# A change to a kernel

A Trainium2 kernel in raw Bass. Each change is traced through the code before it is run; then its result is given, and at the end why.

## The inputs

From the reference program:

~~~python
D_MODEL = 1024
BATCH = 1
SEQ = 512
DEPTH = 2
CTX_LEN = 256
GRID_W = 64
HA = 8
DH_A = 64
DV_A = 2 * DH_A
D_A = HA * DV_A
ROPE_BASE = 10000.0
Q_BLOCK = 128
F_GROUPS = 4
F_GROUP_W = 128
D_F = F_GROUPS * F_GROUP_W
HC = 8
HS_C = 64
D_C = HC * HS_C
LORA_W = 64
LORA_A = 64
LORA_G = 128
D_CS = 2 * D_C + 2 * LORA_W + 2 * LORA_A
D_CO = D_C + LORA_G
N_BRANCH = 3
D_FF = 2816
CONV_W = 3
LN_EPS = 1e-5
GN_EPS = HS_C * 1e-5
HEAD_NORM_EPS = 1e-5
IN_GROUPS = (('q', HA * 2 * DH_A), ('k', HA * 2 * DH_A), ('v', D_A), ('f', D_F),
             ('cs', D_CS), ('co', D_CO), ('gate', N_BRANCH * D_MODEL))
D_IN = 2 * HA * 2 * DH_A + D_A + D_F + D_CS + D_CO + N_BRANCH * D_MODEL
kernel_name = 'hybrid_diffattn_fnet_rwkv7_prefix_block'
_drawn_inputs = setup_inputs
def setup_inputs(seed: int = 0) -> dict:
    key = jax.random.key(seed)
    ks = iter(jax.random.split(key, 40))
    f32 = jnp.float32
    L, D = DEPTH, D_MODEL
    beta = (8.0 * DEPTH) ** -0.25
    def nrm(shape, scale):
        return scale * jax.random.normal(next(ks), shape, f32)
    def unif(shape, lo, hi):
        return jax.random.uniform(next(ks), shape, f32, lo, hi)
    return {
        'x': nrm((BATCH, SEQ, D), 1.0),
        'c': nrm((BATCH, D), 1.0),
        'ctx': nrm((BATCH, CTX_LEN, D), 1.0),
        'c_ctx': nrm((D,), 1.0),
        'ada_w': nrm((L, D, 6 * D), 0.5 * D ** -0.5),
        'ada_b': nrm((L, 6 * D), 0.01),
        'w_in': nrm((L, D, D_IN), D ** -0.5),
        'lam_qk': nrm((L, 4, DH_A), 0.1),
        'subln_g': 1.0 + nrm((L, DV_A), 0.02),
        'tshift_mu': unif((L, 2, D_CS + D_CO), 0.0, 0.5),
        'rw_w0': unif((L, 2, D_C), -5.0, 0.0),
        'rw_w2': nrm((L, 2, LORA_W, D_C), 0.5 * LORA_W ** -0.5),
        'rw_a0': nrm((L, 2, D_C), 0.5),
        'rw_a2': nrm((L, 2, LORA_A, D_C), 0.5 * LORA_A ** -0.5),
        'rw_g2': nrm((L, LORA_G, D_C), LORA_G ** -0.5),
        'rw_kk': 1.0 + nrm((L, D_C), 0.1),
        'rw_ka': 1.0 + nrm((L, D_C), 0.1),
        'rw_rk': nrm((L, HC, HS_C), 0.1),
        'rw_lnw': 1.0 + nrm((L, D_C), 0.02),
        'rw_lnb': nrm((L, D_C), 0.02),
        'w_pa': nrm((L, D_A, D), D_A ** -0.5),
        'w_pf': nrm((L, D_F, D), D_F ** -0.5),
        'w_pc': nrm((L, D_C, D), D_C ** -0.5),
        'w_o': nrm((L, D, D), beta * D ** -0.5),
        'ln1_g': 1.0 + nrm((L, D), 0.02),
        'ln1_b': nrm((L, D), 0.02),
        'ffn_up': nrm((L, D, 2 * D_FF), D ** -0.5),
        'ffn_conv': nrm((L, CONV_W, D_FF), CONV_W ** -0.5),
        'ffn_conv_b': nrm((L, D_FF), 0.02),
        'ffn_down': nrm((L, D_FF, D), beta * D_FF ** -0.5),
        'ln2_g': 1.0 + nrm((L, D), 0.02),
        'ln2_b': nrm((L, D), 0.02),
    }
def setup_inputs(seed=0):
    import zlib
    import numpy as np
    out = dict(_drawn_inputs(seed))
    spreads = {}
    factors = {'ctx': 3.386,
     'ada_b': 8.0,
     'lam_qk': 8.0,
     'subln_g': 43.045,
     'rw_w2': 8.0,
     'rw_a0': 6.398,
     'rw_a2': 7.756,
     'rw_kk': 8.0,
     'rw_ka': 6.442,
     'rw_rk': 3.454,
     'rw_lnw': 64.0,
     'rw_lnb': 52.939,
     'ffn_conv_b': 21.412}
    for name, (base, spread) in spreads.items():
        noise = np.random.default_rng([zlib.crc32(name.encode()), seed]).standard_normal(out[name].shape)
        drawn = base * np.exp(spread * noise) if base else spread * noise
        out[name] = __import__('jax').numpy.asarray(drawn.astype(out[name].dtype))
    for name, factor in factors.items():
        out[name] = (out[name] * factor).astype(out[name].dtype)
    return out
~~~

## The kernel

This version passes the check below. Parts that the changes do not touch are left out, as marked.

~~~python
import math
from contextlib import ExitStack, contextmanager
import numpy as np
import concourse.bass as bass
from concourse import mybir
F32 = mybir.dt.float32
I32 = mybir.dt.int32
F32R = mybir.dt.float32r
ALU = mybir.AluOpType
ACT = mybir.ActivationFunctionType
AX = mybir.AxisListType
P = 128
D_MODEL, SEQ, CTX_LEN, DEPTH, GRID_W = 1024, 512, 256, 2, 64
TOK = SEQ + CTX_LEN
KT = D_MODEL // P
LT, CT = SEQ // P, CTX_LEN // P
NT = LT + CT
HA, DH_A, DV = 8, 64, 128
# ... lines 19 to 45 left out
def tables():
# ... lines 47 to 62 left out
    tok = np.arange(SEQ)
# ... lines 64 to 71 left out
    for name, n in (("dft_lat", SEQ), ("dft_ctx", CTX_LEN)):
        k = np.arange(n)
        at = 2 * np.pi * (np.outer(k, k) % n) / n
        s = 1.0 / math.sqrt(n * F_GROUP_W)
        both = np.stack([np.cos(at) * s, -np.sin(at) * s])
# ... lines 77 to 79 left out
def stage(nc, done=None):
    sems = {}
    def sem(name):
        if name not in sems:
            sems[name] = nc.alloc_semaphore(nc.get_next_instruction_name() + "_" + name)
        return sems[name]
    with nc.Block(no_gpsimd_drain=True) as block:
        yield block, sem
    if sems:
        nc.clear_and_free_semaphores(list(sems.values()))
# ... lines 90 to 95 left out
def program(nc, A, out):
    with ExitStack() as top:
        def sb(scope, name, shape, dt=F32):
            return scope.enter_context(nc.sbuf_tensor(nc.get_next_instruction_name() + "_" + name, shape, dt))
        ps = top.enter_context(nc.psum_tensor("ps", [P, 4096], F32))
        bank = lambda b, n=512, o=0: ps[:, b * 512 + o:b * 512 + o + n]
# ... lines 102 to 134 left out
        def ada_copy(act, sem, u, b):
# ... lines 136 to 138 left out
            for j in range(4):
                m = act.activation(ada_row[32 * j:32 * j + 2, :], ps[32 * j:32 * j + 2, b * 512:(b + 1) * 512], ACT.Copy)
# ... lines 141 to 158 left out
        with ExitStack() as sc, stage(nc) as (block, sem):
# ... lines 160 to 183 left out
            def _(sp):
                for dst, at, n, src in row_src:
                    sp.dma_start(dst[at:at + n, :], src).then_inc(sem("rows_in"), 16)
                sp.dma_start(x[:, 0:LT, :], A["x"].rearrange("b (t p) d -> p (b t) d", p=P)).then_inc(sem("x_in"), 16)
                sp.dma_start(x[:, LT:NT, :], A["ctx"].rearrange("b (t p) d -> p (b t) d", p=P)).then_inc(sem("x_in"), 16)
# ... lines 189 to 217 left out
            def _(dve):
# ... lines 219 to 231 left out
                for l in range(DEPTH):
# ... lines 233 to 235 left out
                    dve.tensor_tensor(nlam[l][:, :], lexp[:, l, 1:2], lexp[:, l, 0:1], ALU.subtract).then_inc(sem("half"), 1)
                    dve.tensor_tensor(mu_own[l][:, :], a[:, PA["mu0"]:PA["mu0"] + 15], a[:, PA["mu1"]:PA["mu1"] + 15],
                                      ALU.add).then_inc(sem("half"), 1)
                    dve.wait_ge(sem("half"), 2 * l + 2)
# ... lines 240 to 242 left out
        def norm(l, i_shift, i_scale, nt, h):
            lat, ctx = LT, nt - LT
            n_tok = nt * P
            with ExitStack() as sc, stage(nc) as (block, sem):
# ... lines 247 to 285 left out
                def _(act):
                    act.wait_ge(sem("var"), 1)
                    act.activation(rs[:, 0:nt], rs[:, 0:nt], ACT.Sqrt).then_inc(sem("std"), 1)
                    for j in range(KT):
# ... lines 290 to 292 left out
                        for s, (at, n) in enumerate(BOTH if ctx else LAT):
                            m = act.activation(hf[:, j % 3, at:at + n], bank(2 * (j % 4), n, at), ACT.Identity, bias=sh(j, s), scale=sl(j, s))
# ... lines 295 to 310 left out
        def split_hi(act, sem, rings, n, kt=KT):
# ... lines 312 to 315 left out
            act.activation(rings[1][:, n % n_split, 0:kt, :], rings[0][:, n % n_raw, 0:kt, :], ACT.Copy).then_inc(sem("w_hi"), 1)
        def split_lo(eng, sem, rings, n, kt=KT):
# ... lines 318 to 321 left out
        def fm_product(pe, dst, w, a, ks, kt, widths):
            for k in ks:
                for i, (wi, ai) in enumerate(((0, 0), (0, 1), (1, 0))):
                    for at, n in widths:
                        m = pe.matmul(dst[:, at:at + n], w[wi][:, k, :], a[ai][:, k, at:at + n],
# ... lines 327 to 331 left out
        BOTH = ((0, SEQ), (SEQ, CTX_LEN))
        LAT = ((0, SEQ),)
        def rwkv_inputs(l, h, last):
            mains = (R_W, R_A, 0, 1, 2, 3, R_G, 10, 11, 12, 13, 4, 5, 6, 7)
            N = len(mains)
# ... lines 337 to 339 left out
            with ExitStack() as s2, stage(nc) as (block, sem):
# ... lines 341 to 357 left out
                width = lambda t: sum(w for _, w in seqs(t))
# ... lines 359 to 363 left out
                def _(sp):
# ... lines 365 to 373 left out
                    for n in range(N):
# ... lines 375 to 393 left out
                    if ada:
                        ada_load(sp, sem, ring, N, ada[N])
                    store(N - 3)
                    store_lora(6)
                    store(N - 2)
                    store_lora(7)
                    store(N - 1)
# ... lines 401 to 404 left out
                    for i in range(3):
                        sp.wait_ge(sem(f"rv_out{i}"), 16 * len(range(7 + (i - 7) % 3, N, 3)))
# ... lines 407 to 410 left out
                def _(pe):
                    def beside(p):
                        if p in LORA:
                            i = LORA[p]
                            which, t, (at, n) = i // 8, i // 2 % 4, BOTH[i % 2]
# ... lines 416 to 423 left out
                            for d in range(2):
                                r = slice(64 * d, 64 * d + 64)
                                m = pe.matmul(bank(4 + d, n), wl[which][r, t * P:(t + 1) * P], wa[r, which, at:at + n], start=True, stop=True)
                            m.then_inc(sem("lora_mm"), 1)
                        if p in SUMS:
# ... lines 429 to 432 left out
                            for at, n in BOTH:
                                m = pe.matmul(side[0:HC, at:at + n], hd[:, t, :], kk[:, t, at:at + n], start=t == 0, stop=t == CTILES - 1)
                            if t == CTILES - 1:
                                m.then_inc(sem("kk_ss"), 1)
                        if p in SPREAD:
# ... lines 438 to 442 left out
                            for at, n in BOTH:
                                m = pe.matmul(side[:, at:at + n], hdT[:, t, :], inv[:, at:at + n], start=True, stop=True)
                            m.then_inc(sem("spread"), 1)
                    for n in range(N):
# ... lines 447 to 457 left out
                    if ada:
                        ada_step(pe, sem, ring, N, 6)
                        ada_flip(pe, sem, 1, 7)
                    beside(2 * N)
                @block.scalar
                def _(act):
                    def beside(p):
                        if p in LORA:
                            i = LORA[p]
                            which, t, (at, n) = i // 8, i // 2 % 4, BOTH[i % 2]
# ... lines 468 to 470 left out
                            for d in range(2):
                                m = act.activation(lo[:, i // 2 % 2, d, at:at + n], bank(4 + d, n), ACT.Sigmoid,
# ... lines 473 to 478 left out
                    for n in range(N):
                        if n + 1 < N:
# ... lines 481 to 486 left out
                        act.activation(raw(n)[:, 0:w], p_of(n)[:, 0:w], ACT.Copy,
# ... lines 488 to 503 left out
                def _(pool):
                    for n in range(N):
                        split_lo(pool, sem, rings, n)
                @block.vector
                def _(dve):
# ... lines 509 to 511 left out
                    for n in range(N):
                        t = mains[n]
                        if n == N - 1:
                            normed(1)
                        dve.wait_ge(sem("own"), n + 1)
                        for i, (at, w) in enumerate(seqs(t)):
                            o, p = raw(n)[:, at:at + w], p_of(n)[:, at:at + w]
                            dve.scalar_tensor_tensor(o[:, 1:w], p[:, 0:w - 1], pa[l][:, PA["mu0"] + t:PA["mu0"] + t + 1],
                                                     o[:, 1:w], ALU.mult, ALU.add).then_inc(sem(f"prev{i}"), 1)
                        for i, (at, w) in enumerate(seqs(t)):
                            o, p = raw(n)[:, at:at + w], p_of(n)[:, at:at + w]
                            dve.wait_ge(sem(f"prev{i}"), n + 1 if i == 0 else sum(len(seqs(mains[j])) > 1 for j in range(n + 1)))
# ... lines 524 to 533 left out
                        if n == N - 2:
# ... lines 535 to 539 left out
        def rwkv_scan(l, s2, h, last):
# ... lines 541 to 563 left out
            at = [(SEQ, SEQ + P), (SEQ + P, SEQ)] + [(g * P, SEQ - P - g * P) for g in range(LT)]
            want = [not last] * CT + [True] * LT
            n_fm = [6 if w else 5 for w in want]
            n_pr = [6 if w else 4 for w in want]
            before = lambda n, g, d: 2 * sum(n[:g]) + d * n[g]
            y_before = lambda g: 2 * sum(want[:g])
# ... lines 570 to 575 left out
            ends = [sum(p <= s for p, _ in pieces) for s in range(len(slots))]
# ... lines 577 to 598 left out
            rows = lambda i: slice(64 * i, 64 * i + 64)
            side = lambda ap, n_lv, odd: ap.rearrange("p (n w b) -> p n w b", w=2, b=LEVELS[n_lv + 1])[:, :, odd, :]
            state_of = lambda g, q: S[(2 * g + q) % 3]
            with stage(nc) as (block, sem):
                @block.sync
                def _(sp):
# ... lines 605 to 607 left out
                    def inputs(g):
                        for d in range(2):
                            r = slice(at[g][d], at[g][d] + P)
                            raw_of = lambda i: raw_d[:, i:i + CTILES, r]
                            if g:
                                sp.wait_ge(sem("fm"), before(n_fm, g - 1, d) + n_fm[g - 1])
                                if want[g - 1]:
                                    sp.wait_ge(sem(f"rk_out{d}"), 16 * sum(want[:g]))
# ... lines 616 to 621 left out
                            if want[g]:
                                if sum(want[:g]) >= 2:
# ... lines 624 to 626 left out
                    def put_rk(g):
                        for d in range(2):
                            sp.wait_ge(sem("rk"), y_before(g) + d + 1)
                            sp.dma_start(rk_d[:, d, :, at[g][d]:at[g][d] + P], g3(rk[d][:, :])).then_inc(sem(f"rk_out{d}"), 16)
                    def put_y(g):
                        for d in range(2):
                            sp.wait_ge(sem("Ysum"), y_before(g) + d + 1)
                            sp.dma_start(y_d[:, d, :, at[g][d]:at[g][d] + P], g3(yo[d][:, :])).then_inc(sem(f"y_out{d}"), 16)
# ... lines 635 to 641 left out
                    for s, (j, _, widths) in enumerate(slots):
                        if s + 3 < len(slots):
                            load(s + 3)
                        w = sum(w for _, w in widths)
# ... lines 646 to 662 left out
                    for d in range(2):
                        sp.wait_ge(sem(f"y_out{d}"), 16 * sum(want))
                        sp.wait_ge(sem(f"rk_out{d}"), 16 * sum(want))
# ... lines 666 to 700 left out
                                pe.wait_ge(sem("S"), 2 * g)
# ... lines 702 to 806 left out
                            pe.wait_ge(sem("S"), 2 * g + q) if g or q else None
# ... lines 808 to 848 left out
                                    pe.wait_ge(sem("S"), 2 * g + 2)
# ... lines 850 to 868 left out
                def _(act):
                    def copy_pieces(g, *points):
                        for p in points:
                            for i, s, (c0, n_c), ks in parts[span[p, g][0]:span[p, g][1]]:
                                if ks[-1] == KT - 1:
# ... lines 874 to 876 left out
                                    act.activation(res[:, s % 2, c0:c0 + n_c], bank(6 + i % 2, n_c), ACT.Copy,
# ... lines 878 to 895 left out
                    for g in range(N_G):
                        for d in range(2):
                            for n_tm, (b, dst) in enumerate(((0, Kttm), (1, Btm), (2, Ktm), (3, Vtm))):
                                act.wait_ge(sem("tmm"), 8 * g + 4 * d + n_tm + 1)
                                act.activation(dst[d][:, :], bank(b), ACT.Copy).then_inc(sem("tm"), 1)
                            copy_pieces(g, f"prod{d}", f"turn{d}")
                        for n_lv in range(5):
                            for d in range(2):
# ... lines 904 to 906 left out
                                act.activation(side(Y[d][:, :], n_lv, d), side(bank(4 + d), n_lv, d), ACT.Copy).then_inc(sem(f"Y{d}"), 1)
# ... lines 908 to 910 left out
                        for d in range(2):
                            act.wait_ge(sem("MVmm"), 2 * g + d + 1)
                            act.activation(MV[d][:, :], bank(d), ACT.Copy).then_inc(sem("MV"), 1)
                        copy_pieces(g, "W1")
                        for d in range(2):
                            act.wait_ge(sem("W2mm"), 2 * g + d + 1)
                            for q in range(2):
                                r = rows(chunk_of(d, q))
                                act.activation(W2s[q][r, :], ps[r, (4 + d) * 512:(5 + d) * 512], ACT.Copy).then_inc(sem("W2"), 1)
# ... lines 920 to 922 left out
                        if want[g]:
                            for d in range(2):
# ... lines 925 to 927 left out
                                act.activation(yo[d][:, :], bank(4 + d), ACT.Copy).then_inc(sem("YR"), 1)
                        copy_pieces(g, "S1", "end")
                @block.vector
                def _(dve):
                    def sums(g, d):
                        n = 2 * g + d
                        rev = slice(None, None, -1) if d else slice(None)
# ... lines 935 to 954 left out
                    def scaled(g, d):
# ... lines 956 to 966 left out
                        if want[g]:
                            dve.wait_ge(sem("exp"), 4 * n + 4)
                            dve.wait_ge(sem(f"r{d}"), 16 * (sum(want[:g]) + 1))
# ... lines 970 to 982 left out
                    for g in range(N_G):
# ... lines 984 to 1030 left out
                        half = lambda b: ps[:, b * 512:(b + 2) * 512].rearrange("p (b c) -> p b c", b=2)[:, :, 0:256]
                        for q in range(2):
                            S_q, S_n = state_of(g, q), state_of(g, q + 1)
                            if q:
                                dve.wait_ge(sem("S"), 2 * g + q)
# ... lines 1036 to 1040 left out
                                    dve.wait_ge(sem("S"), 2 * g)
# ... lines 1042 to 1049 left out
                            dve.tensor_tensor(U[q][:, :].rearrange("p (b c) -> p b c", b=2), half(0),
# ... lines 1051 to 1054 left out
                            dve.tensor_tensor(s_n, s_n, half(2), ALU.add).then_inc(sem("S"), 1)
                            if q == 0 and g + 1 < N_G:
                                scaled(g + 1, 1)
                        if want_y:
                            for d in range(2):
# ... lines 1060 to 1062 left out
                                dve.tensor_tensor(y, y, half(2 * d).rearrange("p i (t c) -> p t i c", t=CTILES), ALU.add).then_inc(sem("Ysum"), 1)
        def rwkv_output(l, oc, last):
            seqs = LAT if last else BOTH
            n_tok = SEQ if last else TOK
            with ExitStack() as sc, stage(nc) as (block, sem):
# ... lines 1068 to 1085 left out
                def _(pool):
                    for t in range(CTILES):
                        pool.wait_ge(sem(f"in{t}"), 48)
                        pool.tensor_tensor(oc[:, t, 0:n_tok], yd[:, 0, t, 0:n_tok], yd[:, 1, t, 0:n_tok], ALU.add).then_inc(sem("y"), 1)
                        r = rkd[:, 0, t, 0:n_tok]
                        pool.tensor_tensor(r, r, rkd[:, 1, t, 0:n_tok], ALU.add).then_inc(sem("rk_sum"), 1)
                        pool.wait_ge(sem("rk_sum"), t + 1)
                        pool.tensor_scalar(r, r, col("rk", t), None, ALU.mult).then_inc(sem("rk"), 1)
                @block.tensor
                def _(pe):
                    pe.wait_ge(sem("g2"), 32)
                    for t in range(CTILES):
                        def by(dst, stat, mov, name):
                            for at, n in seqs:
                                m = pe.matmul(dst[:, at:at + n], stat, mov[:, at:at + n], start=True, stop=True)
                            m.then_inc(sem(name), 1)
                        if t:
                            pe.wait_ge(sem("done"), t)
                        pe.wait_ge(sem("y"), t + 1)
                        by(pr(0), blkones[:, :], oc[:, t, :], "mean")
                        by(pr(1), g2[:, t * P:(t + 1) * P], gd, "gate")
                        pe.wait_ge(sem("rk"), t + 1)
                        by(pr(2), blkones[:, :], rkd[:, 0, t, :], "bonus")
                        pe.wait_ge(sem("sq"), t + 1)
                        by(pr(3), blkones[:, :], sq[:, t % 2, :], "var")
                @block.scalar
                def _(act):
                    for t in range(CTILES):
                        act.wait_ge(sem("yc"), t + 1)
                        act.activation(sq[:, t % 2, 0:n_tok], yc[:, t % 2, 0:n_tok], ACT.Square).then_inc(sem("sq"), 1)
                        act.wait_ge(sem("v"), t + 1)
                        act.activation(sq[:, t % 2, 0:n_tok], sq[:, t % 2, 0:n_tok], ACT.Sqrt).then_inc(sem("std"), 1)
                        act.wait_ge(sem("yn"), t + 1)
                        act.activation(yc[:, t % 2, 0:n_tok], yc[:, t % 2, 0:n_tok], ACT.Identity, bias=col("lnb", t),
                                       scale=col("lnw", t)).then_inc(sem("yl"), 1)
                @block.vector
                def _(dve):
                    steps = [0]
                    def link(ins):
                        steps[0] += 1
                        ins.then_inc(sem("dve"), 1)
                        dve.wait_ge(sem("dve"), steps[0])
                    for t in range(CTILES):
                        c, s, y = yc[:, t % 2, 0:n_tok], sq[:, t % 2, 0:n_tok], oc[:, t, 0:n_tok]
                        dve.wait_ge(sem("mean"), t + 1)
                        dve.scalar_tensor_tensor(c, pr(0), -1.0 / HS_C, y, ALU.mult, ALU.add).then_inc(sem("yc"), 1)
                        dve.wait_ge(sem("bonus"), t + 1)
                        dve.wait_ge(sem("yc"), t + 1)
                        link(dve.tensor_tensor(y, pr(2), vf[:, t, 0:n_tok], ALU.mult))
                        dve.wait_ge(sem("var"), t + 1)
                        dve.tensor_scalar(s, pr(3), 1.0 / HS_C, GN_EPS, ALU.mult, ALU.add).then_inc(sem("v"), 1)
                        dve.wait_ge(sem("std"), t + 1)
                        link(dve.reciprocal(s, s))
                        dve.tensor_tensor(c, c, s, ALU.mult).then_inc(sem("yn"), 1)
                        dve.wait_ge(sem("yl"), t + 1)
                        link(dve.tensor_tensor(y, y, c, ALU.add))
                        dve.wait_ge(sem("gate"), t + 1)
                        dve.tensor_tensor(y, y, pr(1), ALU.mult).then_inc(sem("done"), 1)
        def attention(l, oa, last):
            nq = LT if last else NT
            q_seqs = LAT if last else BOTH
            q_tok = SEQ if last else TOK
            units = [(j, u) for j in range(HA) for u in range(nq)]
            N = len(units)
            score = lambda n, c, w, o=0: ps[:, ((2 * n + c) % 3) * 1024 + o:((2 * n + c) % 3) * 1024 + o + w]
            aT_ps = lambda a, b: ps[:, 3072 + a:3072 + b]
# ... lines 1152 to 1158 stand in the diff
                ss = sb(so, "ss", [P, N])
                with ExitStack() as sc, stage(nc) as (block, sem):
                    rope = sb(sc, "rope", [P, 2, SEQ])
                    qp = sb(sc, "q_plain", [P, 2, TOK])
                    kp = sb(sc, "k_plain", [P, 2, TOK])
                    vp = sb(sc, "v_fm", [P, 2, TOK])
                    qr = sb(sc, "q_rot", [P, 2, SEQ])
                    kr = sb(sc, "k_rot", [P, 2, SEQ])
                    vt = sb(sc, "v_tm", [P, 2, NT, P])
                    shuf = sb(sc, "shuf", [P, 2, SEQ])
                    rcos = sb(sc, "rcos", [P, 2, SEQ])
                    E = sb(sc, "E", [P, 3, 2, TOK])
                    mx = sb(sc, "mx", [P, 3, 2])
                    rec = sb(sc, "rec", [P, 3])
                    ratio = sb(sc, "ratio", [P, 3])
                    at = sb(sc, "a_T", [P, 2, TOK])
                    sq = sb(sc, "o_sq", [P, 2, NT, P])
                    swap = list(range(16, 32)) + list(range(16))
                    @block.sync
                    def _(sp):
                        sp.dma_start(rope[:, :, :], A["rope"]).then_inc(sem("rope"), 16)
                        for j in range(HA):
                            if j >= 2:
                                sp.wait_ge(sem("s1_mm"), (j - 1) * nq)
                                sp.wait_ge(sem("v_mm"), j - 1)
                                sp.wait_ge(sem("rot"), 2 * (j - 1))
                            sp.dma_start(qp[:, j % 2, 0:q_tok], proj_d[J_Q + j, :, 0:q_tok]).then_inc(sem(f"q_in{j % 2}"), 16)
                            sp.dma_start(kp[:, j % 2, :], proj_d[J_K + j]).then_inc(sem(f"k_in{j % 2}"), 16)
# ... lines 1187 to 1255 stand in the diff
                            act.wait_ge(sem("v_mm"), j + 1)
                            act.activation(vt[:, j % 2, :, :].rearrange("p t d -> p (t d)"), aT_ps(0, TOK), ACT.Copy).then_inc(sem("vt"), 1)
# ... lines 1258 to 1284 stand in the diff
                    def _(pool):
                        def rotate(j):
                            for i in range(2):
                                n = 2 * j + i
                                pool.wait_ge(sem(f"{'qk'[i]}_in{j % 2}"), 16 * (j // 2 + 1))
                                if n >= 2:
                                    pool.wait_ge(sem("rot"), n - 1)
                                pool.tensor_tensor(rcos[:, i, :], (qp, kp)[i][:, j % 2, 0:SEQ], rope[:, 0, :], ALU.mult).then_inc(sem("rcos"), 1)
                                pool.wait_ge(sem("rcos"), n + 1)
                                pool.wait_ge(sem("shuf"), n + 1)
                                pool.tensor_tensor(shuf[:, i, :], shuf[:, i, :], rope[:, 1, :], ALU.mult).then_inc(sem("rsin"), 1)
                                pool.wait_ge(sem("rsin"), n + 1)
                                if j >= 2:
                                    pool.wait_ge(sem("s1_mm"), (j - 1) * nq)
                                pool.tensor_tensor((qr, kr)[i][:, j % 2, :], shuf[:, i, :], rcos[:, i, :], ALU.add).then_inc(sem("rot"), 1)
                        pool.wait_ge(sem("rope"), 16)
                        rotate(0)
                        for j in range(HA):
                            if j + 1 < HA:
                                rotate(j + 1)
                            if j >= 2:
                                pool.wait_ge(sem("ss"), j - 1)
                            for u in range(nq):
                                pool.wait_ge(sem("o_read"), j * nq + u + 1)
                                o = oq[:, j * nq + u, :]
                                m = pool.tensor_tensor(sq[:, j % 2, u, :], o, o, ALU.mult)
                            m.then_inc(sem("sq"), 1)
                    @block.vector
                    def _(dve):
                        def shuffle(j):
                            for i in range(2):
                                n = 2 * j + i
                                dve.wait_ge(sem(f"{'qk'[i]}_in{j % 2}"), 16 * (j // 2 + 1))
                                if n >= 2:
                                    dve.wait_ge(sem("rot"), n - 1)
                                dve.stream_shuffle(shuf[:, i, :], (qp, kp)[i][:, j % 2, 0:SEQ], swap).then_inc(sem("shuf"), 1)
                        def maximum(n, c):
                            w = n_keys(units[n][1])
                            if n >= 3 and c == 0:
                                dve.wait_ge(sem("exp1"), n - 2)
                            dve.wait_ge(sem(f"s{c}_mm"), n + 1)
                            dve.tensor_reduce(mx[:, n % 3, c:c + 1], score(n, c, w), AX.X, ALU.max, negate=True).then_inc(sem(f"max{c}"), 1)
                        def combine(n):
                            w = n_keys(units[n][1])
                            dve.wait_ge(sem("exp0"), n + 1)
                            dve.wait_ge(sem("exp1"), n + 1)
                            dve.reciprocal(rec[:, n % 3:n % 3 + 1], sm[:, n, 1:2]).then_inc(sem("rec"), 1)
                            dve.wait_ge(sem("rec"), n + 1)
                            dve.scalar_tensor_tensor(ratio[:, n % 3:n % 3 + 1], sm[:, n, 0:1], nlam[l][:, :], rec[:, n % 3:n % 3 + 1],
                                                     ALU.mult, ALU.mult).then_inc(sem("ratio"), 1)
                            dve.wait_ge(sem("ratio"), n + 1)
                            dve.scalar_tensor_tensor(E[:, n % 3, 1, 0:w], E[:, n % 3, 1, 0:w], ratio[:, n % 3:n % 3 + 1], E[:, n % 3, 0, 0:w],
                                                     ALU.mult, ALU.add).then_inc(sem("a"), 1)
# ... lines 1338 to 1364 stand in the diff
                    p_of = lambda j: ps[:, (j % 4) * 1024:(j % 4) * 1024 + q_tok]
                    @block.vector
                    def _(dve):
                        dve.scalar_tensor_tensor(rr[:, :], sm[:, :, 0], HEAD_EPS, sm[:, :, 0], ALU.mult, ALU.mult).then_inc(sem("eps"), 1)
                        dve.wait_ge(sem("eps"), 1)
                        dve.scalar_tensor_tensor(rr[:, :], ss[:, :], 1.0 / DV, rr[:, :], ALU.mult, ALU.add).then_inc(sem("ms"), 1)
                        dve.wait_ge(sem("std"), 1)
                        dve.reciprocal(rr[:, :], rr[:, :]).then_inc(sem("rec"), 1)
                        dve.wait_ge(sem("rec"), 1)
                        for j in range(HA):
                            o = oq[:, j * nq:(j + 1) * nq, :]
                            dve.tensor_tensor(o, o, bc(rr[:, j * nq:(j + 1) * nq], P, 2), ALU.mult).then_inc(sem("on"), 1)
                    @block.tensor
                    def _(pe):
                        for j in range(HA):
                            pe.wait_ge(sem("on"), j + 1)
                            if j >= 4:
                                pe.wait_ge(sem("oa"), j - 3)
                            for u in range(nq):
                                m = pe.transpose(p_of(j)[:, u * P:(u + 1) * P], oq[:, j * nq + u, :], ident[:, :])
                            m.then_inc(sem("oT"), 1)
                    @block.scalar
                    def _(act):
                        act.wait_ge(sem("ms"), 1)
                        act.activation(rr[:, :], rr[:, :], ACT.Sqrt).then_inc(sem("std"), 1)
                        for j in range(HA):
                            act.wait_ge(sem("oT"), j + 1)
                            act.activation(oa[:, j, 0:q_tok], p_of(j), ACT.Copy, scale=subln[l][:, :]).then_inc(sem("oa"), 1)
        def fourier(l, of, last):
            seqs = LAT if last else BOTH
            n_tok = SEQ if last else TOK
            nt = n_tok // P
            with ExitStack() as sc, stage(nc) as (block, sem):
                dw = sb(sc, "dft_w", [P, 2 * P])
                dl = sb(sc, "dft_lat", [P, 2, LT, SEQ])
                dc = sb(sc, "dft_ctx", [P, 2, CT, CTX_LEN])
                f = sb(sc, "f", [P, F_GROUPS, TOK])
                z = sb(sc, "z", [P, 2, NT, 2 * P])
                @block.sync
                def _(sp):
                    sp.dma_start(f[:, :, 0:n_tok], proj_d[J_F:J_F + F_GROUPS, :, 0:n_tok].rearrange("j p n -> p j n")).then_inc(sem("f"), 16)
                    sp.dma_start(dw[:, :], A["dft_w"]).then_inc(sem("dft"), 16)
                    sp.dma_start(dl[:, :, :, :], A["dft_lat"]).then_inc(sem("dft"), 16)
                    sp.dma_start(dc[:, :, :, :], A["dft_ctx"]).then_inc(sem("dft"), 16)
                @block.tensor
                def _(pe):
                    pe.wait_ge(sem("f"), 16)
                    pe.wait_ge(sem("dft"), 48)
                    for j in range(F_GROUPS):
                        for t in range(nt):
                            if j and t % 2 == 0:
                                pe.wait_ge(sem("z"), 3 * (j - 1) + t // 2 + 1 if nt == 6 else 2 * (j - 1) + t // 2 + 1)
                            m = pe.matmul(ps[:, 1024 + t * 256:1280 + t * 256], f[:, j, t * P:(t + 1) * P], dw[:, :],
                                          start=True, stop=True)
                            if t % 2:
                                m.then_inc(sem("zmm"), 1)
                        pe.wait_ge(sem("z"), (nt // 2) * (j + 1))
                        if j:
                            pe.wait_ge(sem("of"), j)
                        for i in range(2 * LT):
                            m = pe.matmul(bank(6), z[:, j % 2, i % LT, (i // LT) * P:(i // LT + 1) * P], dl[:, i // LT, i % LT, :],
                                          start=i == 0, stop=i == 2 * LT - 1)
                        if not last:
                            for i in range(2 * CT):
                                m = pe.matmul(bank(7, 256), z[:, j % 2, LT + i % CT, (i // CT) * P:(i // CT + 1) * P], dc[:, i // CT, i % CT, :],
                                              start=i == 0, stop=i == 2 * CT - 1)
# ... lines 1431 to 1440 left out
                def _(act):
                    for j in range(F_GROUPS):
                        act.wait_ge(sem("ofmm"), j + 1)
                        act.activation(of[:, j, 0:n_tok], ps[:, 3072:3072 + n_tok], ACT.Copy).then_inc(sem("of"), 1)
        def merge(l, b, w_name, o, kt, y, last):
            seqs = LAT if last else BOTH
            n_tok = SEQ if last else TOK
            with ExitStack() as sc, stage(nc) as (block, sem):
                rings = weight_rings(sc, 3, 2)
                pair = sb(sc, "o_hi", [P, kt, TOK], F32R), sb(sc, "o_lo", [P, kt, TOK], F32R)
# ... lines 1451 to 1463 left out
                def _(pe):
                    for j in range(KT):
# ... lines 1466 to 1468 left out
                        for k in range(kt):
                            if j == 0:
                                pe.wait_ge(sem("o_lo"), k + 1)
                            m = fm_product(pe, p_of(j), slot(rings, j), pair, (k,), kt, seqs)
                        m.then_inc(sem("w_used"), 1)
                @block.scalar
                def _(act):
                    split_hi(act, sem, rings, 0, kt)
                    for k in range(kt):
                        act.activation(pair[0][:, k, 0:n_tok], o[:, k, 0:n_tok], ACT.Copy).then_inc(sem("o_hi"), 1)
# ... lines 1479 to 1485 left out
                def _(dve):
                    for k in range(kt):
                        dve.wait_ge(sem("o_hi"), k + 1)
                        dve.tensor_tensor(pair[1][:, k, 0:n_tok], o[:, k, 0:n_tok], pair[0][:, k, 0:n_tok].bitcast(F32),
                                          ALU.subtract).then_inc(sem("o_lo"), 1)
                    for j in range(KT):
                        dve.wait_ge(sem("w_used"), j + 1)
                        dve.wait_ge(sem("gate"), j + 1)
                        if b and j >= 2:
                            dve.wait_ge(sem("sum"), j - 1)
                        dve.tensor_tensor(out_of(j), gt[:, j % 3, 0:n_tok], p_of(j), ALU.mult).then_inc(sem("gated"), 1)
                        if b:
                            dve.wait_ge(sem("gated"), j + 1)
                            dve.tensor_tensor(y[:, j, 0:n_tok], y[:, j, 0:n_tok], out_of(j), ALU.add).then_inc(sem("sum"), 1)
# ... lines 1500 to 1503 left out
        def gate_rows(sc, l, i_mod, streams):
            g = sb(sc, "gate_row", [P, 2, D_MODEL])
            with ExitStack() as s2, stage(nc) as (block, sem):
# ... lines 1507 to 1522 left out
                def _(act):
                    for s in range(streams):
                        act.wait_ge(sem("row"), s + 1)
                        act.activation(g[:, s, :], ps[:, s * 1024:(s + 1) * 1024], ACT.Copy)
            return g
        def out_proj(l, y, last):
            nt = LT if last else NT
# ... lines 1530 to 1554 left out
        def norm_tail(block, sem, sc, nt, p_of, gate, tmp, lg, lb, wait_x):
# ... lines 1556 to 1559 left out
            def _(dve):
# ... lines 1561 to 1563 left out
                def first(t):
# ... lines 1565 to 1567 left out
                    dve.tensor_tensor(tmp[:, t % 2, :], p_of(t), gate[:, t // LT, :], ALU.mult).then_inc(sem("z1"), 1)
# ... lines 1569 to 1600 left out
        def ffn(l, hf, h, last):
            seqs = LAT if last else BOTH
            n_tok = SEQ if last else TOK
            nt = n_tok // P
            with ExitStack() as s2, stage(nc) as (block, sem):
# ... lines 1606 to 1623 left out
                def _(act):
                    def own(j):
# ... lines 1626 to 1628 left out
                        act.activation(cv[:, j % 2, 0:n_tok], p_of(2 * j), ACT.Copy, scale=tap(1, j)).then_inc(sem("own"), 1)
# ... lines 1630 to 1646 left out
                def _(dve):
                    def conv(j):
                        dve.wait_ge(sem("own"), j + 1)
                        for i, (at, n) in enumerate(seqs):
                            o, p = cv[:, j % 2, at:at + n], p_of(2 * j)[:, at:at + n]
                            dve.scalar_tensor_tensor(o[:, 1:n], p[:, 0:n - 1], tap(0, j), o[:, 1:n], ALU.mult, ALU.add).then_inc(sem(f"prev{i}"), 1)
                        for i, (at, n) in enumerate(seqs):
                            o, p = cv[:, j % 2, at:at + n], p_of(2 * j)[:, at:at + n]
# ... lines 1655 to 1664 left out
        def ffn_down(l, hf, last):
            nt = LT if last else NT
            with ExitStack() as sc:
                gate = gate_rows(sc, l, 5, 1 if last else 2)
                with stage(nc) as (block, sem):
# ... lines 1670 to 1721 left out
                    def _(dve):
                        dve.wait_ge(sem("ln"), 32)
                        for n in range(2):
                            c = slice(n * 512, (n + 1) * 512)
                            for t in range(nt):
# ... lines 1727 to 1730 left out
                                dve.tensor_tensor(part[:, i % 2, :], bank(t), gate[:, t // LT, c], ALU.mult).then_inc(sem("z1"), 1)
# ... lines 1732 to 1764 left out
        for l in range(DEPTH):
# ... lines 1766 to 1786 left out
            with ExitStack() as sc:
                hf = sb(sc, "hf", [P, FT, SEQ if last else TOK])
                with ExitStack() as s2:
                    h = activation_pair(s2)
                    norm(l, 3, 4, LT if last else NT, h)
                    ffn(l, hf, h, last)
                ffn_down(l, hf, last)
        with stage(nc) as (block, sem):
            @block.sync
            def _(sp):
                sp.dma_start(out.rearrange("b (t p) d -> p (b t) d", p=P), x[:, 0:LT, :]).then_inc(sem("out"), 16)
# ... lines 1798 to 1801 left out
def kernel(**inputs):
# ... lines 1803 to 1812 left out
    out = nc.dram_tensor("out_0", (1, SEQ, D_MODEL), _mybir.dt.float32, kind="ExternalOutput").ap()
# ... lines 1814 to 1816 left out
~~~

## The check

Each version is built for the chip and then run in the instruction-level simulator with its race detector on. The run must end, and the outputs must be finite and agree with the reference within bounds. A version can fail by a data race, a semaphore race, a deadlock, NaN or inf, wrong values, a read of memory that it has not written, or a refusal by the build. The simulator fills memory that was never written with NaN and refuses most reads of bytes that still belong to an earlier tile.

## Change 1, to the kernel above

~~~diff
--- before.py
+++ after.py
@@ -1152,7 +1152,6 @@
             o_ps = bank(7, P, 384)
             n_keys = lambda u: TOK if u < LT else CTX_LEN
             k_tiles = lambda u: range(NT) if u < LT else range(LT, NT)
-            n_lat = lambda n: sum(1 for _, u in units[:n] if u < LT)
             with ExitStack() as so:
                 oq = sb(so, "o_tm", [P, N, P])
                 sm = sb(so, "sm", [P, N, 2])
@@ -1187,69 +1186,72 @@
                             sp.dma_start(vp[:, j % 2, :], proj_d[J_V + j]).then_inc(sem(f"v_in{j % 2}"), 16)
                     @block.tensor
                     def _(pe):
-                        def v_turn(j, n_read):
+                        def v_turn(j, n_turned):
                             pe.wait_ge(sem(f"v_in{j % 2}"), 16 * (j // 2 + 1))
-                            if n_read:
-                                pe.wait_ge(sem("o_read"), n_read)
+                            if n_turned:
+                                pe.wait_ge(sem("aT"), n_turned)
                             for t in range(NT):
                                 m = pe.transpose(aT_ps(t * P, (t + 1) * P), vp[:, j % 2, t * P:(t + 1) * P], ident[:, :])
                             m.then_inc(sem("v_mm"), 1)
-                        def scores(n):
+                        def ready(n):
                             j, u = units[n]
                             if u == 0:
                                 pe.wait_ge(sem("rot"), 2 * j + 2)
                                 pe.wait_ge(sem(f"q_in{j % 2}"), 16 * (j // 2 + 1))
                                 pe.wait_ge(sem(f"k_in{j % 2}"), 16 * (j // 2 + 1))
-                            qs = slice(u * P, (u + 1) * P)
+                        def scores(pair):
+                            for n, c in pair:
+                                if c == 0:
+                                    ready(n)
                             half = lambda c: slice(c * DH_A, (c + 1) * DH_A)
-                            k0 = SEQ if u < LT else 0
-                            if n >= 2:
-                                pe.wait_ge(sem("exp1"), n - 1)
-                            if u < LT:
-                                pe.matmul(score(n, 0, SEQ), qr[half(0), j % 2, qs], kr[half(0), j % 2, :], start=True, stop=True)
-                                if n >= 1:
-                                    pe.wait_ge(sem("exp0"), n)
-                                pe.matmul(score(n, 1, SEQ), qr[half(1), j % 2, qs], kr[half(1), j % 2, :], start=True, stop=True)
-                            pe.matmul(score(n, 0, CTX_LEN, k0), qp[half(0), j % 2, qs], kp[half(0), j % 2, SEQ:TOK],
-                                      start=True, stop=True).then_inc(sem("s0_mm"), 1)
-                            if n >= 1:
-                                pe.wait_ge(sem("exp0"), n)
-                            pe.matmul(score(n, 1, CTX_LEN, k0), qp[half(1), j % 2, qs], kp[half(1), j % 2, SEQ:TOK],
-                                      start=True, stop=True).then_inc(sem("s1_mm"), 1)
+                            for n, c in pair:
+                                j, u = units[n]
+                                if u < LT:
+                                    pe.matmul(score(n, c, SEQ), qr[half(c), j % 2, u * P:(u + 1) * P], kr[half(c), j % 2, :],
+                                              start=True, stop=True)
+                            for n, c in pair:
+                                j, u = units[n]
+                                pe.matmul(score(n, c, CTX_LEN, SEQ if u < LT else 0), qp[half(c), j % 2, u * P:(u + 1) * P],
+                                          kp[half(c), j % 2, SEQ:TOK], start=True, stop=True).then_inc(sem(f"s{c}_mm"), 1)
                         def turn(n, n_v):
                             j, u = units[n]
                             pe.wait_ge(sem("a"), n + 1)
                             pe.wait_ge(sem("vt"), n_v)
                             if n:
-                                pe.wait_ge(sem("o_read"), n)
+                                pe.wait_ge(sem("aT"), n)
                             for i in range(len(k_tiles(u))):
+                                if i == 4 and n:
+                                    pe.wait_ge(sem("o_read"), n)
                                 m = pe.transpose(aT_ps(i * P, (i + 1) * P), E[:, n % 3, 1, i * P:(i + 1) * P], ident[:, :])
-                                if i == min(4, len(k_tiles(u))) - 1:
-                                    m.then_inc(sem("aT_lo_mm"), 1)
-                            if u < LT:
-                                m.then_inc(sem("aT_hi_mm"), 1)
-                        def values(n):
+                            m.then_inc(sem("aT_mm"), 1)
+                        def values(n, n_v):
                             j, u = units[n]
                             kts = k_tiles(u)
-                            pe.wait_ge(sem("aT_lo"), n + 1)
-                            pe.wait_ge(sem("aT_hi"), n_lat(n + 1))
+                            pe.wait_ge(sem("aT"), n + 1)
+                            pe.wait_ge(sem("vt"), n_v)
+                            if n:
+                                pe.wait_ge(sem("o_read"), n)
                             for i, kt in enumerate(kts):
                                 m = pe.matmul(o_ps, at[:, n % 2, i * P:(i + 1) * P], vt[:, j % 2, kt, :],
                                               start=i == 0, stop=i == len(kts) - 1)
                             m.then_inc(sem("o"), 1)
                         pe.wait_ge(sem("rope"), 16)
-                        scores(0)
+                        scores(((0, 0),))
                         v_turn(0, 0)
-                        scores(1)
+                        scores(((0, 1), (1, 0)))
                         n_v = 1
                         for n, (j, u) in enumerate(units):
+                            if n + 1 < N:
+                                pe.wait_ge(sem("exp0"), n + 1)
+                                pe.wait_ge(sem("exp1"), n + 1)
+                                scores(((n + 1, 1), (n + 2, 0)) if n + 2 < N else ((n + 1, 1),))
+                            if n:
+                                values(n - 1, n_v)
                             turn(n, n_v)
-                            if n + 2 < N:
-                                scores(n + 2)
-                            values(n)
                             if u == 1 and j + 1 < HA:
                                 v_turn(j + 1, n + 1)
                                 n_v += 1
+                        values(N - 1, n_v)
                     @block.scalar
                     def _(act):
                         def v_copy(j):
@@ -1258,27 +1260,24 @@
                         def soft(n, c):
                             w = n_keys(units[n][1])
                             if n >= 3 and c == 0:
-                                act.wait_ge(sem("aT_lo_mm"), n - 2)
-                                if n_lat(n - 2):
-                                    act.wait_ge(sem("aT_hi_mm"), n_lat(n - 2))
+                                act.wait_ge(sem("aT_mm"), n - 2)
                             act.wait_ge(sem(f"max{c}"), n + 1)
                             act.activation(E[:, n % 3, c, 0:w], score(n, c, w), ACT.Exp, bias=mx[:, n % 3, c:c + 1],
                                            accum_out=sm[:, n, c:c + 1]).then_inc(sem(f"exp{c}"), 1)
                         soft(0, 0)
+                        v_copy(0)
                         soft(0, 1)
-                        v_copy(0)
+                        soft(1, 0)
                         for n, (j, u) in enumerate(units):
-                            w = min(n_keys(u), 512)
+                            w = n_keys(u)
                             if n + 1 < N:
-                                soft(n + 1, 0)
-                            act.wait_ge(sem("aT_lo_mm"), n + 1)
+                                soft(n + 1, 1)
+                            act.wait_ge(sem("aT_mm"), n + 1)
                             if n >= 2:
                                 act.wait_ge(sem("o"), n - 1)
-                            act.activation(at[:, n % 2, 0:w], aT_ps(0, w), ACT.Copy).then_inc(sem("aT_lo"), 1)
-                            if n + 1 < N:
-                                soft(n + 1, 1)
-                            act.wait_ge(sem("o"), n + 1)
-                            act.activation(oq[:, n, :], o_ps, ACT.Copy).then_inc(sem("o_read"), 1)
+                            act.activation(at[:, n % 2, 0:w], aT_ps(0, w), ACT.Copy).then_inc(sem("aT"), 1)
+                            if n + 2 < N:
+                                soft(n + 2, 0)
                             if u == 1 and j + 1 < HA:
                                 v_copy(j + 1)
                     @block.gpsimd
@@ -1338,27 +1337,27 @@
                         def square_sums(j):
                             dve.wait_ge(sem("sq"), j + 1)
                             dve.reduce_sum(ss[:, j * nq:(j + 1) * nq], sq[:, j % 2, 0:nq, :], AX.X).then_inc(sem("ss"), 1)
+                        def o_copy(n):
+                            dve.wait_ge(sem("o"), n + 1)
+                            dve.tensor_copy(oq[:, n, :], o_ps).then_inc(sem("o_read"), 1)
                         dve.wait_ge(sem("rope"), 16)
                         shuffle(0)
-                        for n in range(2):
-                            maximum(n, 0)
-                            maximum(n, 1)
-                        combine(0)
+                        maximum(0, 0)
+                        maximum(0, 1)
+                        maximum(1, 0)
                         for n, (j, u) in enumerate(units):
-                            if u < LT:
-                                dve.wait_ge(sem("aT_hi_mm"), n_lat(n + 1))
-                                if n >= 2:
-                                    dve.wait_ge(sem("o"), n - 1)
-                                dve.tensor_copy(at[:, n % 2, 512:TOK], aT_ps(512, TOK)).then_inc(sem("aT_hi"), 1)
+                            combine(n)
                             if n + 1 < N:
-                                combine(n + 1)
+                                maximum(n + 1, 1)
+                            if n:
+                                o_copy(n - 1)
                             if n + 2 < N:
                                 maximum(n + 2, 0)
-                                maximum(n + 2, 1)
                             if u == 0 and j + 1 < HA:
                                 shuffle(j + 1)
                             if u == 2 and j:
                                 square_sums(j - 1)
+                        o_copy(N - 1)
                         square_sums(HA - 1)
                 with ExitStack() as sc, stage(nc) as (block, sem):
                     rr = sb(sc, "orr", [P, N])
~~~

### Trace

1. Hunks in order.
 - `n_lat` is removed.
 - PE: `v_turn` waits on `aT` instead of `o_read`. `scores` takes pairs across units. `turn` has one increment, `aT_mm`, and an `o_read` wait at `i == 4`. `values` is delayed by one unit and waits on `aT`, `vt` and `o_read`. Buffers touched: score slots in banks 0-5, `aT_ps` in banks 6-7, `o_ps` in bank 7, `at`, `vt`.
 - ACT: `soft` waits on `aT_mm`. The prologue is reordered. One copy now moves all of `aT_ps` to `at`. The `oq` copy leaves ACT.
 - DVE: `o_copy` is added and owns `o_read`. The `at` high copy is gone, and `combine` and `maximum` are reordered.

2. Names. `n_lat`, `aT_lo`, `aT_hi`, `aT_lo_mm` and `aT_hi_mm` have no remaining use in the attention code. `aT_mm` is incremented once per `turn`, `aT` once per ACT copy, `o_read` once per `o_copy`. Each has one producing engine. No SBUF tensor is added.

3. Score slots: does a pair overwrite scores still being read? The slot is `(2n+c)%3`. (0,0), (0,1) and (1,0) take slots 0, 1, 2. At n=0 the pair (1,1), (2,0) takes slots 0 and 1, last used by (0,0) and (0,1). PE has waited for `exp0` >= 1 and `exp1` >= 1, and each Exp waited for its `max`, so the DVE read is finished too. At n=4 the pair (5,1), (6,0) has indices 11 and 12, slots 2 and 0; units (4,0) and (4,1) have indices 8 and 9, slots 2 and 0, and the waits are 5 and 5. The live (n+1,0) has index 2n+2, the third slot. At n=N-2 the pair is `((n + 1, 1),)` alone; at N-1 there is none. This closes.

4. Row tiles: c=0 uses partitions 0-63 and c=1 uses 64-127, so adjacent matmuls may run together in different row tiles. The Trainium skill's PSUM page makes one bank written from two row tiles a collision. For two latent units, the latent writes go to the first bank of slots A and B, and the context writes to their second banks. When (3,1) is latent and (4,0) is context, the writes are A0, A1 and B0. When (5,1) is context and (6,0) is latent, they are B0, A0 and B1. The preceding pair's last write is index 2n+2, the slot not in the new pair. No bank sees both row tiles in neighbouring matmuls.

5. Inputs of the pairs. `ready(n)` runs only for c=0, and (n,0) is always issued before (n,1), so its waits cover both. May `sp` overwrite `qp` early? It waits `s1_mm` >= (j-1)*nq, which is the s1 matmul of the last unit of head j-2; its s0 matmul came earlier, and PE matmuls complete in program order. `qr` is guarded in `rotate` by the same count.

6. Bank 7 is shared by `aT_ps` columns 512-767 and `o_ps`. The PE order for a middle latent n=7 (j=1, u=1) is: scores; `values(6)`, which waits `aT` >= 7, `vt` >= 2 and `o_read` >= 6; `turn(7)`, which waits `a` >= 8 and `aT` >= 7 and, before i=4, `o_read` >= 7; then `v_turn(2, 8)`, which waits `aT` >= 8.
 - PE write against DVE read: `values(6)` follows `o_copy(5)`. Tiles 4 and 5 of `turn(7)` follow `o_copy(6)`.
 - Does `v_turn`, which lost its `o_read` wait, write bank 7 beside `o_copy`? In the loop it is issued only at u=1, a latent unit with n >= 1, so `turn(n)` has already waited `o_read` >= n, and no `values` lies between.
 - ACT read against DVE read: the ACT copy of unit 7 needs `aT_mm` >= 8, after `o_copy(6)`; `o_copy(7)` needs `values(7)`, which waits `aT` >= 8.
 - `v_copy(2)` against `values(7)`: `n_v` is 3 by then, so `values(7)` waits `vt` >= 3.

 At n=0 no `o` exists. `v_turn(0, 0)` is followed by `turn(0)`, which waits `vt` >= 1.

7. Context units. `turn(4)` makes two tiles in bank 6 and never reaches i=4, so it may run beside `o_copy(3)` in bank 7. ACT copies 256 columns of bank 6. Then `values(4)` waits `o_read` >= 4. Different banks, no conflict.

8. Accumulation bits: a transpose in bank 7 can clear written-bits. `values` runs its matmuls from start to stop with nothing between, and the following transposes only clear bits, leaving the data. `o_copy` has read it in any case.

9. Rings.
 - `at[:, n % 2]`: ACT waits `o` >= n-1, so `values(n-2)` is done.
 - `E[:, n % 3]`: `soft(n, 0)` waits `aT_mm` >= n-2, so `turn(n-3)` is done, and that followed `a` >= n-2, which covers the read of half 0.
 - `mx`: `maximum(n, 0)` waits `exp1` >= n-2, and ACT runs (n-3,0) before (n-3,1).
 - `vt[:, j % 2]`: `v_copy(j+1)` overwrites head j-1. Its last reader, `values(j*nq-1)`, is issued at n=j*nq, before `v_turn(j+1)` at j*nq+1, whose `v_mm` is the wait.
 - `rec` and `ratio` keep their self-waits.

10. Deadlock: trace the start. PE (0,0) and v_turn; DVE max(0,0); ACT soft(0,0), v_copy(0); PE (0,1), (1,0); DVE max(0,1), max(1,0); ACT soft(0,1), soft(1,0). At n=0: DVE combine(0); PE scores (1,1), (2,0), then turn(0); DVE max(1,1), then max(2,0); ACT soft(1,1), copy, soft(2,0).
 - Middle n: can `turn(n)` at i=4 wait for ever on `o_copy(n-1)`? That stands behind combine(n) and max(n+1,1), whose scores PE issued before `values(n-1)`, so it proceeds.
 - ACT soft(n+1,1) needs only max(n+1,1). `values(n-1)` needs the copy from the previous ACT iteration.
 - `v_copy(j+1)` follows soft(n+2,0), which needs max(n+2,0), placed on DVE after o_copy(n-1) and independent of PE's next iteration.
 - Last n: `values(N-1)` follows copy N-1, and DVE ends with `o_copy(N-1)`, then `square_sums(HA - 1)`.

11. Pool. `rotate(j+1)` stands behind the squares of head j-1, needing `o_read` >= j*nq. `o_copy(j*nq-1)` comes in DVE iteration j*nq, before that iteration's `shuffle(j + 1)`. PE asks for `rot` of head j+1 at u=nq-2, which is u=2 when nq=4, while the shuffle was at u=0. `square_sums(j-1)` at u=2 also follows that `o_copy`. `shuffle(j+1)` waits `rot` up to 2j+2, which PE needed already for head j, and loads whose gates are `s1_mm` >= j*nq, `v_mm` >= j and `rot` >= 2j. Nothing cycles.

12. New operands. `dve.tensor_copy(oq[:, n, :], o_ps)` reads fp32 PSUM and writes SBUF on DVE, which is legal. The ACT copy spans banks 6-7 with 768 columns, as `v_copy` does with the same range. Pool reads `oq` behind `o_read`.

13. Weighing. No fault was found in slots, banks, rings or progress. The riskiest access is `v_turn` writing bank 7 without its own `o_read` wait. `if i == 4 and n: pe.wait_ge(sem("o_read"), n)` in the preceding latent `turn` closes it. The arithmetic is the same as before, so the forecast is that the version passes.

Verdict before the run: it passes the check (chance of passing: 94 in 100).

### Result

The version passed the check. It also gave the right result on a Trainium2 chip.

## Why change 1 passed

A near version failed with a data race:

~~~text
PsumBankConflict: PSUM bank conflict (core 0): Activation READ(ps) and the earlier PE WRITE(ps) both use PSUM bank 7, partitions 0-31, and nothing orders them: the earlier instruction is PE instruction #9269 and engine Activation is only synchronized with PE instructions through #9260.
Prior Instruction I-13526 :  PE Matmult out=[dt.float32@ps_set+3968:[[4096, 128], [1, 128]]] in=[dt.float32@I-13377_v_tm_set+640:[[1536, 128], [1, 128]], dt.float32@I-13384_a_T_set+1408:[[1536, 128], [1, 128]]] start_tensor_calc=False stop_tensor_calc=True tile_size=(128, 128) tile_position=(0, 0)  update:S[I-13494_o]++1
[cut]
~~~

From that version to this one:

~~~diff
--- before.py
+++ after.py
@@ -1225,8 +1225,9 @@
                                 m = pe.transpose(aT_ps(i * P, (i + 1) * P), E[:, n % 3, 1, i * P:(i + 1) * P], ident[:, :])
                             m.then_inc(sem("aT_mm"), 1)
-                        def values(n):
+                        def values(n, n_v):
                             j, u = units[n]
                             kts = k_tiles(u)
                             pe.wait_ge(sem("aT"), n + 1)
+                            pe.wait_ge(sem("vt"), n_v)
                             if n:
                                 pe.wait_ge(sem("o_read"), n)
@@ -1246,10 +1247,10 @@
                                 scores(((n + 1, 1), (n + 2, 0)) if n + 2 < N else ((n + 1, 1),))
                             if n:
-                                values(n - 1)
+                                values(n - 1, n_v)
                             turn(n, n_v)
                             if u == 1 and j + 1 < HA:
                                 v_turn(j + 1, n + 1)
                                 n_v += 1
-                        values(N - 1)
+                        values(N - 1, n_v)
                     @block.scalar
                     def _(act):
~~~

The easiest place to break is bank 7, which holds both `aT_ps` columns 512-767 and `o_ps`. `v_turn` fills banks 6-7, and ACT's `v_copy` reads all 768 columns. `values(n)` now runs one iteration after unit n's `turn`, so at u = 1 it follows `v_turn(j + 1, n + 1)`. Its other waits, `aT` and `o_read`, say nothing about `v_copy`: ACT issues `v_copy` after the `aT` increment, and DVE owns `o_read`. Only `pe.wait_ge(sem("vt"), n_v)`, with `n_v` already raised, keeps the write behind the copy.

The near version lacked that line. Its message names a PE matmul to `ps` column 3968, which is 7 × 512 + 384, or `o_ps`. Its operands, `v_tm` at 640 and `a_T` at 1408 (768 + 640), are tile 5 of an odd unit of an even head, the last matmul of a latent unit. The ACT read is not printed by name. It is `v_copy`: the `at` copies up to unit n come before the matmul by its `aT` wait, a later `at` copy waits for a later `aT_mm`, which orders it after that matmul, and the repair adds only the `vt` wait.

The rule is the message's bank conflict, and the PSUM skill page agrees: a ScalarE read and a TensorE write in one bank and quadrant must be ordered. The near version on a chip: not run.

The trace in hindsight. The forecast was right. Step 6 decided it: "`v_copy(2)` against `values(7)`: `n_v` is 3 by then, so `values(7)` waits `vt` >= 3". The recount agrees: `n_v` starts at 1 and rises after units 1 and 7, and `values(7)` is issued in iteration 8. The near version left this pair open; the message reports the same fault at an even head, while unit 7 belongs to head 1. Step 13 ranked the neighbouring `v_turn` write as riskiest; that write is indeed closed by the `i == 4` wait. The result settles steps 10 and 11 on progress under the simulator. The row-tile order of step 4 rests on the code and the skill page; the chip run gave the right result.

To carry over. When work that writes a shared PSUM bank is moved one iteration later, list every engine that reads that bank in the interval it now crosses, and find a wait for each one, including the reader of another tensor in the same bank.
